# Two gated layers, token mixing then stick-breaking attention, with RMS norms

A Trainium2 kernel in Tile, and a series of changes to it. Each change is traced through the code, then its result is given.

Each large product is cut into 512-column blocks. Weights arrive by DMA, `cut` splits them into high and low `F32R` parts, and `terms` adds three matmuls per plane into PSUM banks of `ps_acc`. A `Pair` treats two column blocks at once: `head` and `body` use a seven-product scheme for the first planes, and `column` adds the planes in `rest`. Evacuations run on the scalar and vector engines, and most transposes and the attention steps sit in `queue`, from which `tick` and `drain` take them in order. SBUF pools share slots by tag, and the framework derives every semaphore from the tiles that each instruction reads and writes. While `chain` is non-empty, `load` also fixes the issue order of the loads.

## The inputs

The reference program's inputs, by name, type and shape:

~~~text
x: float32 [1, 256, 2048]
norm_g: float32 [2, 2048]
a_w_in: float32 [1, 2048, 12288]
a_v_norm_g: float32 [1, 4096]
a_w_s: float32 [1, 16, 128, 128]
a_b_s: float32 [1, 16, 128]
a_w_out: float32 [1, 4096, 2048]
b_w_in: float32 [1, 2048, 8192]
b_w_out: float32 [1, 2048, 2048]
final_g: float32 [2048]
~~~

## The kernel

This version passes the check below.

~~~python
from contextlib import ExitStack
import concourse.bass as bass
import concourse.tile as tile
from concourse import mybir
from concourse.masks import make_identity
from concourse._compat import with_exitstack
F32 = mybir.dt.float32
F32R = mybir.dt.float32r
BF16 = mybir.dt.bfloat16
AF = mybir.ActivationFunctionType
ALU = mybir.AluOpType
P = 128
EPS = 1e-6
CB = 512
WARM = 9
KS_A = 4
KS_GU = 4
KS_B = 4
KS_O = 4
KS_F = 4
@with_exitstack
def trunk_kernel(ctx: ExitStack, tc: tile.TileContext, x, xt, gcols, wst, a_w_in, a_v_norm_g,
                 a_w_out, b_w_in, b_w_out, final_g, out):
    nc = tc.nc
    PSUM = bass.MemoryType.PSUM
    NT, D = x.shape[1], x.shape[2]
    S = NT * P
    W = a_w_out.shape[0]
    G = wst.shape[1]
    GD = W // G
    H = D // P
    KD = D // P
    NC = D // CB
    NV = W // CB
    TPB = CB // P
    GPB = CB // GD
    QS = float(P) ** -0.5
    const = ctx.enter_context(tc.tile_pool(name="const", bufs=1))
    big = ctx.enter_context(tc.tile_pool(name="big", bufs=1))
    wraw = ctx.enter_context(tc.tile_pool(name="wraw", bufs=3))
    wspl = ctx.enter_context(tc.tile_pool(name="wspl", bufs=5))
    sraw = ctx.enter_context(tc.tile_pool(name="sraw", bufs=1))
    jk = ctx.enter_context(tc.tile_pool(name="jk", bufs=2))
    ps_acc = ctx.enter_context(tc.tile_pool(name="ps_acc", bufs=5, space=PSUM))
    ps_ms = ctx.enter_context(tc.tile_pool(name="ps_ms", bufs=3, space=PSUM))
    ident = const.tile([P, P], F32, name="ident")
    make_identity(nc, ident)
    half = const.tile([P, NT], F32, name="half")
    nc.vector.memset(half, -0.5)
    tbl = const.tile([P, NT], F32, name="tbl")
    nc.scalar.activation(tbl, half, AF.Gelu_apprx_tanh)
    warm = jk.tile([P, CB], BF16, tag="junk", name="warm")
    nc.vector.memset(warm, 0.0)
    for i in range(WARM):
        wps = ps_acc.tile([P, CB], F32, tag="acc", name=f"wps{i}")
        nc.tensor.matmul(wps, warm[:, 0:P], warm, start=True, stop=True)
    NG = 2 * KD
    cols = const.tile([P, NG + G], F32, name="cols")
    nc.scalar.dma_start(cols, gcols)
    ssq = const.tile([P, NT, 3, NV], F32, name="ssq")
    def f(ap):
        return ap.bitcast(F32)
    def rstd(idx, nparts, n, name):
        tot = const.tile([P, NT], F32, name=f"{name}_tot")
        nc.vector.tensor_reduce(tot, ssq[:, :, idx, 0:nparts], axis=mybir.AxisListType.X, op=ALU.add)
        ms = const.tile([P, NT], F32, name=f"{name}_ms")
        nc.vector.tensor_scalar(ms, tot, 1.0 / n, EPS, op0=ALU.mult, op1=ALU.add)
        r = const.tile([P, NT], F32, name=f"{name}_r")
        nc.gpsimd.tensor_tensor(r, ms, half, op=ALU.pow)
        return r
    def squares(h, c, layer, n):
        for t in range(NT):
            junk = jk.tile([P, CB], BF16, tag="junk", name=f"junk{layer}_{c}_{t}")
            nc.scalar.activation(junk[:, 0:n], h[:, t, c * CB:c * CB + n], AF.Square,
                                 accum_out=ssq[:, t, layer, c:c + 1])
    def cut(raw, n, name, by=2):
        hi = wspl.tile([P, 2, CB], F32R, tag="hi", name=f"{name}_hi")
        lo = wspl.tile([P, 2, CB], F32R, tag="lo", name=f"{name}_lo")
        for i in range(0, n, by):
            sl = slice(i, min(i + by, n))
            nc.scalar.copy(hi[:, sl], raw[:, sl])
            nc.vector.tensor_sub(lo[:, sl], raw[:, sl], f(hi[:, sl]))
        return hi, lo
    def terms(acc, lh, ll, hi, lo, first, last):
        nc.tensor.matmul(acc, lh, hi, start=first, stop=False, skip_group_check=True)
        nc.tensor.matmul(acc, lh, lo, start=False, stop=False, skip_group_check=True)
        nc.tensor.matmul(acc, ll, hi, start=False, stop=last, skip_group_check=True)
    class Left:
        def __init__(self, hi, lo):
            self.hi, self.lo, self.s, self.ks = hi, lo, None, 0
        def part(self, k, t):
            sl = slice(t * P, (t + 1) * P)
            return self.hi[:, k, sl], self.lo[:, k, sl]
        def sums(self, ks, out, name):
            for k0 in range(0, ks, 4):
                n = min(4, ks - k0)
                full = []
                for i in range(2):
                    sl = slice(i * ks + k0, i * ks + k0 + n)
                    fl = sraw.tile([P, 4, S], F32, tag=f"b1{i + 1}_1", name=f"{name}_full{i}{k0}")
                    nc.vector.tensor_add(fl[:, 0:n], f(self.hi[:, sl, :]), f(self.lo[:, sl, :]))
                    full.append(fl)
                a11, a12 = full[0][:, 0:n, 0:P], full[1][:, 0:n, 0:P]
                a21, a22 = full[0][:, 0:n, P:S], full[1][:, 0:n, P:S]
                sm = [sraw.tile([P, 2, 4, P], F32, tag=f"b2{i + 1}_1", name=f"{name}_sm{i}{k0}") for i in range(2)]
                s1, s2, s3, s4 = sm[0][:, 0, 0:n], sm[0][:, 1, 0:n], sm[1][:, 0, 0:n], sm[1][:, 1, 0:n]
                nc.vector.tensor_sub(s1, a21, a22)
                nc.vector.tensor_sub(s3, a21, a11)
                nc.vector.tensor_sub(s2, a11, s1)
                nc.vector.tensor_sub(s4, a12, s2)
                for i, si in enumerate((s1, s2, s3, s4)):
                    o = out[:, :, i, k0:k0 + n]
                    nc.scalar.copy(o[:, 0], si)
                    nc.vector.tensor_sub(o[:, 1], si, f(o[:, 0]))
            self.s, self.ks = out, ks
        def sums_of(self, y, ks, out, name):
            a11, a12 = y[0][:, :, 0:P], y[1][:, :, 0:P]
            a21, a22 = y[0][:, :, P:S], y[1][:, :, P:S]
            s1, s2, s3, s4 = (jk.tile([P, ks, P], F32, tag=f"sg{i % 2}", name=f"{name}_{i}") for i in range(4))
            nc.vector.tensor_sub(s1, a21, a22)
            nc.vector.tensor_sub(s2, a11, s1)
            nc.vector.tensor_sub(s3, a21, a11)
            nc.vector.tensor_sub(s4, a12, s2)
            for i, si in enumerate((s1, s2, s3, s4)):
                o = out[:, :, i, 0:ks]
                nc.scalar.copy(o[:, 0], si)
                nc.vector.tensor_sub(o[:, 1], si, f(o[:, 0]))
            self.s, self.ks = out, ks
        def sum_part(self, i, k):
            return self.s[:, 0, i, k, :], self.s[:, 1, i, k, :]
    queue, wait = [], [0]
    def tick(n):
        wait[0] -= n
        if wait[0] <= 0 and queue:
            wait[0], work = queue.pop(0)
            work()
    def drain():
        while queue:
            queue.pop(0)[1]()
    NOSYNC = mybir.DependencyInfo(mybir.DependencyClass.NoSync, mybir.DependencyReason.DATA)
    chain = [None]
    def ins_of(x):
        return x.ins if hasattr(x, "ins") else x
    def load(out, in_):
        ins = ins_of(nc.sync.dma_start(out, in_))
        if chain:
            if chain[0] is not None:
                tc.add_manual_dep(ins, chain[0], NOSYNC, reason="order of loads")
            chain[0] = ins.name
    class Pair:
        def __init__(self, src, left, nk, name, ks, evac, mid=None):
            self.src, self.left, self.name, self.ks = src, left, name, ks
            self.evac, self.mid = evac, mid
            self.rest = [k for k in range(nk) if k >= 2 * left.ks or k % left.ks >= ks]
            self.groups = [(k, min(2, ks - k)) for k in range(0, ks, 2)]
        def bank(self, nm):
            return ps_acc.tile([P, CB], F32, tag="acc", name=f"{self.name}_{nm}")
        def load(self, i, j):
            tiles = []
            for g, (k, n) in enumerate(self.groups):
                raw = sraw.tile([P, n, CB], F32, tag=f"b{i + 1}{j + 1}_{g}", name=f"{self.name}_b{i}{j}_{g}")
                load(raw, self.src(i * self.left.ks + k, n, j))
                tiles.append(raw)
            return tiles
        def block(self, b, part, acc, nm, first=False):
            for g, (k0, n) in enumerate(self.groups):
                hi, lo = cut(b[g], n, f"{self.name}_{nm}{g}")
                for kk in range(n):
                    k = k0 + kk
                    lh, ll = part(k)
                    terms(acc, lh, ll, hi[:, kk, :], lo[:, kk, :], first and k == 0, k == self.ks - 1)
                tick(1)
                yield
        def minus(self, into, b0, b1):
            for g in range(len(self.groups)):
                nc.vector.tensor_sub(into[g], b0[g], b1[g])
        def plus(self, into, i, j):
            for g, (k, n) in enumerate(self.groups):
                adds.append(nc.gpsimd.dma_start(into[g], self.src(i * self.left.ks + k, n, j), accum_op=ALU.add))
        def head(self):
            left = self.left
            self.b11, self.b12 = self.load(0, 0), self.load(0, 1)
            self.a = self.bank("a")
            yield from self.block(self.b11, lambda k: left.part(k, 0), self.a, "p1", True)
            self.b22 = self.load(1, 1)
            self.minus(self.b11, self.b12, self.b11)
            self.plus(self.b12, 1, 1)
            self.e = self.bank("e")
            yield from self.block(self.b11, lambda k: left.sum_part(0, k), self.e, "p5", True)
            self.b21 = self.load(1, 0)
            for g in range(len(self.groups)):
                nc.vector.tensor_add(self.b11[g], self.b22[g], self.b11[g])
        def body(self):
            left, off = self.left, self.left.ks
            b11, b12, b22, b21 = self.b11, self.b12, self.b22, self.b21
            def block(*args):
                for _ in self.block(*args):
                    pass
            a, e = self.a, self.e
            b = self.bank("b")
            nc.scalar.copy(b, a)
            es = jk.tile([P, CB], F32, tag="es", bufs=1, name=f"{self.name}_es")
            nc.scalar.copy(es, e)
            block(b11, lambda k: left.sum_part(1, k), b, "p6")
            c = self.bank("c")
            nc.scalar.copy(c, b)
            block(b21, lambda k: left.part(off + k, 0), a, "p2")
            self.last_dve = nc.vector.tensor_add(b, b, es)
            block(b12, lambda k: left.sum_part(2, k), c, "p7")
            d = self.bank("d")
            self.last_act = nc.scalar.copy(d, c)
            self.minus(b11, b21, b11)
            block(b22, lambda k: left.sum_part(3, k), b, "p3")
            block(b11, lambda k: left.part(off + k, 1), d, "p4")
            nc.vector.tensor_add(c, c, es)
            self.banks = ((a, d), (b, c))
            if self.mid is not None:
                self.mid(self)
            for _ in self.column(0):
                pass
        def column(self, j):
            left, banks = self.left, self.banks[j]
            for i in range(0, len(self.rest), 2):
                ks = self.rest[i:i + 2]
                raw = wraw.tile([P, 2, CB], F32, tag="raw", name=f"{self.name}_{j}{ks[0]}_raw")
                if ks[1] == ks[0] + 1:
                    load(raw, self.src(ks[0], 2, j))
                else:
                    for kk in range(2):
                        load(raw[:, kk:kk + 1], self.src(ks[kk], 1, j))
                hi, lo = cut(raw, 2, f"{self.name}_{j}{ks[0]}")
                for kk in range(2):
                    for t in range(NT):
                        lh, ll = left.part(ks[kk], t)
                        terms(banks[t], lh, ll, hi[:, kk, :], lo[:, kk, :], False, ks[kk] == self.rest[-1])
                if ks[1] == self.rest[-1]:
                    for t in range(NT):
                        self.evac(j, t, banks[t])
                tick(2)
                yield
    adds, pending = [], []
    def run(pair):
        tail = pending.pop() if pending else iter(())
        for _ in pair.head():
            next(tail, None)
        flush(tail)
        pair.body()
        pending.append(pair.column(1))
    def flush(tail=None):
        for _ in tail if tail is not None else (pending.pop() if pending else ()):
            pass
    def product(src, left, ks, name, evac, before=None):
        banks = [ps_acc.tile([P, CB], F32, tag="acc", name=f"{name}_acc{t}") for t in range(NT)]
        for k0 in ks[::2]:
            if before is not None:
                before(k0)
            raw = wraw.tile([P, 2, CB], F32, tag="raw", name=f"{name}_{k0}_raw")
            nc.sync.dma_start(raw, src(k0, 2))
            hi, lo = cut(raw, 2, f"{name}_{k0}")
            for kk in range(2):
                for t in range(NT):
                    lh, ll = left.part(k0 + kk, t)
                    terms(banks[t], lh, ll, hi[:, kk, :], lo[:, kk, :], k0 + kk == ks[0], k0 + kk == ks[-1])
            if k0 == ks[-2]:
                for t in range(NT):
                    evac(t, banks[t])
            tick(2)
            yield
    def columns(w, c0, c1):
        w3 = w.rearrange("(k p) n -> p k n", p=P)
        def src(k0, n, j):
            n0 = (c0, c1)[j]
            return w3[:, k0:k0 + n, n0:n0 + CB]
        return src
    def block_of(w, n0, n):
        w3 = w.rearrange("(k p) n -> p k n", p=P)
        return lambda k0, m: w3[:, k0:k0 + m, n0:n0 + n]
    def transposed(pt, get):
        for j in range(2):
            for t in range(NT):
                nc.tensor.transpose(pt[:, j, t * P:(t + 1) * P], get(j, t), ident)
    def home(tag, shape, dtype, name):
        return big.tile(shape, dtype, tag=tag, name=name)
    x_hi = home("x_hi", [P, KD, S], F32R, "x0_hi")
    x_lo = home("x_lo", [P, KD, S], F32R, "x0_lo")
    left = Left(x_hi, x_lo)
    vs_ = [home(f"v{i}", [P, NT, W // 2], F32, f"v{i}") for i in range(2)]
    def v_of(t, c0, n):
        i, c = divmod(c0, W // 2)
        return vs_[i][:, t, c:c + n]
    XC = 4
    raws = ("b11_0", "b12_0", "b22_0", "b21_0")
    w4 = a_w_in.rearrange("(k p) (c n) -> p k c n", p=P, n=CB)
    xr = []
    def load_x(i):
        xr.append(sraw.tile([P, XC, S], F32, tag=raws[i], name=f"xr{i}"))
        if i > 0:
            load(xr[i], xt[:, i * XC:(i + 1) * XC, :])
    hc = []
    def load_h(c):
        hc.append(sraw.tile([P, NT, CB], F32, tag=("b11_1", "b12_1", "b21_1", "b22_1")[c], name=f"h0_{c}"))
        load(hc[c], x[:, :, c * CB:(c + 1) * CB])
    def square(i):
        c, t = divmod(i, NT)
        junk = jk.tile([P, CB], BF16, tag="junk", name=f"junk0_{c}_{t}")
        nc.scalar.activation(junk, hc[c][:, t, :], AF.Square, accum_out=ssq[:, t, 0, c:c + 1])
    def split_x(k):
        g = cols[:, k:k + 1]
        xk = xr[k // XC][:, k % XC, :]
        nc.scalar.activation(x_hi[:, k, :], xk, AF.Identity, scale=g)
        nc.vector.scalar_tensor_tensor(x_lo[:, k, :], xk, g, f(x_hi[:, k, :]), op0=ALU.mult, op1=ALU.subtract)
    def evac_v(b, t, bank):
        vs = v_of(t, b * CB, CB)
        nc.scalar.activation(vs, bank, AF.Gelu_apprx_tanh, scale=r1[:, t:t + 1])
        junk = jk.tile([P, CB], BF16, tag="junk", name=f"junkv{b}_{t}")
        nc.scalar.activation(junk, vs, AF.Square, accum_out=ssq[:, t, 1, b:b + 1])
    banks = [[ps_acc.tile([P, CB], F32, tag="acc", name=f"v0_acc{t}{j}") for t in range(NT)] for j in range(2)]
    beyond = {2: lambda: load_x(1), 3: lambda: load_x(2), 4: lambda: load_h(0), 5: lambda: load_x(3),
              6: lambda: load_h(1), 7: lambda: load_h(2)}
    for k in range(KD // 2):
        raw = wraw.tile([P, 2, CB], F32, tag="raw", name=f"v0_{k}_raw")
        if k == 0:
            load_x(0)
            load(xr[0][:, 0:1, :], xt[:, 0:1, :])
            for j in range(2):
                load(raw[:, j], w4[:, k, NV + j, :])
        else:
            if k < XC:
                load(xr[0][:, k:k + 1, :], xt[:, k:k + 1, :])
            load(raw, w4[:, k, NV:NV + 2, :])
        if k in beyond:
            beyond[k]()
        split_x(k)
        hi, lo = cut(raw, 2, f"v0_{k}", by=1 if k == 0 else 2)
        if k >= 6:
            square(k - 6)
        for j in range(2):
            for t in range(NT):
                lh, ll = left.part(k, t)
                terms(banks[j][t], lh, ll, hi[:, j, :], lo[:, j, :], k == 0, False)
    def v_pair0(b):
        p = Pair(columns(a_w_in, W + b * CB, W + (b + 1) * CB), left, KD, f"v{b}", KS_A,
                 lambda j, t, bank: evac_v(b + j, t, bank))
        return p
    p0 = v_pair0(0)
    p0.banks, p0.rest = banks, list(range(KD // 2, KD))
    col = p0.column(0)
    for i in range(KD // 4):
        for k in range(2):
            split_x(KD // 2 + 2 * i + k)
        if i == KD // 4 - 1:
            r1 = rstd(0, NC, D, "n0")
        next(col)
        if i == 0:
            load_h(3)
        if i < 3:
            square(2 + 2 * i)
            square(3 + 2 * i)
    left.sums(max(KS_A, KS_GU), home("xs", [P, 2, 4, max(KS_A, KS_GU), P], F32R, "xs0"), "s0")
    pending.append(p0.column(1))
    for b in range(2, NV, 2):
        run(v_pair0(b))
        chain.clear()
    yc = {}
    def make_yT(k2, tile_):
        yc[k2] = tile_
        pt = ps_ms.tile([P, 2, S], F32, tag="ms", name=f"yT{k2}")
        transposed(pt, lambda j, t: v_of(t, (k2 * 2 + j) * P, P))
        nc.scalar.copy(tile_[:, 0], pt)
        nc.vector.tensor_sub(tile_[:, 1], pt, f(tile_[:, 0]))
    def make_yTs(k2, tag, name):
        all_ = home(tag, [P, 4, 2, 2, S], F32R, name)
        for i in range(4):
            make_yT(k2 + i, all_[:, i])
            yield
    l0 = ctx.enter_context(ExitStack())
    py = l0.enter_context(tc.tile_pool(name="py", bufs=1))
    def yc3(k2):
        return py.tile([P, 2, 2, S], F32R, tag="yc3", bufs=2, name=f"yc3_{k2}")
    with ExitStack() as lg:
        pa = lg.enter_context(tc.tile_pool(name="pa", bufs=1))
        pb = lg.enter_context(tc.tile_pool(name="pb", bufs=2))
        mixed = {}
        rv = None
        def mixing(b, pair):
            vg = pa.tile([P, CB], F32, tag="vg", name=f"vg{b}")
            ws = pb.tile([P, GPB, P], F32, tag="ws", name=f"ws{b}")
            with tc.issue_after(ins_of(adds[-1])):
                nc.gpsimd.dma_start(vg, a_v_norm_g[0:1, b * CB:(b + 1) * CB].to_broadcast([P, CB]))
                nc.gpsimd.dma_start(ws, wst[:, b * GPB:(b + 1) * GPB, :])
            wh = pb.tile([P, GPB, P], F32R, tag="wh", name=f"wh{b}")
            wl = pb.tile([P, GPB, P], F32R, tag="wl", name=f"wl{b}")
            with tc.issue_after(ins_of(pair.last_act)), tc.issue_after(ins_of(pair.last_dve)):
                nc.gpsimd.affine_select(ws, ws, pattern=[[0, GPB], [1, P]], compare_op=ALU.is_ge, fill=0.0,
                                        base=0, channel_multiplier=-1)
                nc.scalar.copy(wh, ws)
                nc.vector.tensor_sub(wl, ws, f(wh))
            mixed[b] = []
            for t in range(NT):
                vh = pb.tile([P, CB], F32R, tag="vh", name=f"vh{b}_{t}")
                vl = pb.tile([P, CB], F32R, tag="vl", name=f"vl{b}_{t}")
                vs = v_of(t, b * CB, CB)
                nc.scalar.activation(vh, vs, AF.Identity, scale=rv[:, t:t + 1])
                nc.vector.scalar_tensor_tensor(vl, vs, rv[:, t:t + 1], f(vh), op0=ALU.mult, op1=ALU.subtract)
                mp = ps_ms.tile([P, CB], F32, tag="ms", name=f"mix{b}_{t}")
                for j in range(GPB):
                    o = mp[:, j * GD:(j + 1) * GD]
                    sl = slice(j * GD, (j + 1) * GD)
                    nc.tensor.matmul(o, wh[:, j, :], vh[:, sl], start=True, stop=False)
                    nc.tensor.matmul(o, wh[:, j, :], vl[:, sl], start=False, stop=False)
                    nc.tensor.matmul(o, wl[:, j, :], vh[:, sl], start=False, stop=True)
                ym = pa.tile([P, CB], F32, tag=f"ym{t}", name=f"ym{b}_{t}")
                nc.vector.tensor_mul(ym, mp, vg)
                mixed[b].append(ym)
        def evac_gu(b, j, t, bank):
            ym = mixed[b][t]
            if j == 0:
                sg = jk.tile([P, CB], F32, tag=f"sg{t}", name=f"sg{b}_{t}")
                nc.scalar.activation(sg, bank, AF.Silu, scale=r1[:, t:t + 1])
                for i in range(GPB):
                    g = b * GPB + i
                    sl = slice(i * GD, (i + 1) * GD)
                    nc.vector.scalar_tensor_tensor(ym[:, sl], ym[:, sl], cols[:, NG + g:NG + g + 1], sg[:, sl],
                                                   op0=ALU.add, op1=ALU.mult)
            else:
                y = v_of(t, b * CB, CB)
                nc.scalar.activation(y, bank, AF.Gelu_apprx_tanh, scale=r1[:, t:t + 1])
                nc.vector.tensor_mul(y, y, ym)
        def mid_gu(b, pair):
            nonlocal rv
            if rv is None:
                rv = rstd(1, NV, W, "nv")
            mixing(b, pair)
            if b == NV - 1:
                flush(make_yTs(0, "xs", "yc0"))
                for k2 in (12, 13):
                    make_yT(k2, yc3(k2))
        for b in range(NV):
            run(Pair(columns(a_w_in, 2 * W + b * CB, b * CB), left, KD, f"gu{b}", KS_GU,
                     lambda j, t, bank, b=b: evac_gu(b, j, t, bank), mid=lambda pair, b=b: mid_gu(b, pair)))
        flush()
    hs = ctx.enter_context(tc.tile_pool(name="hs", bufs=1, space=bass.MemoryType.DRAM)).tile([P, NT, D], F32, name="hs")
    po = l0.enter_context(tc.tile_pool(name="po", bufs=1))
    KY = W // P
    class YLeft(Left):
        def part(self, k, t):
            sl = slice(t * P, (t + 1) * P)
            return yc[k // 2][:, 0, k % 2, sl], yc[k // 2][:, 1, k % 2, sl]
        def ready(self):
            full = [sraw.tile([P, KS_O, S], F32, tag=f"b21_{i}", name=f"so_full{i}") for i in range(2)]
            for i in range(2):
                for k2 in range(KS_O // 2):
                    y = yc[i * KS_O // 2 + k2]
                    nc.vector.tensor_add(full[i][:, 2 * k2:2 * k2 + 2], f(y[:, 0]), f(y[:, 1]))
            self.sums_of(full, KS_O, home("v1", [P, 2, 4, KS_O, P], F32R, "so"), "so_sm")
    class HLeft(Left):
        def part(self, k, t):
            sl = slice(t * P, (t + 1) * P)
            i, k = divmod(k, KD // 2)
            return x1[i][:, 0, k, sl], x1[i][:, 1, k, sl]
    yl0, left1 = YLeft(None, None), HLeft(None, None)
    hb, x1 = {}, {}
    def load_hb(c):
        hb[c] = po.tile([P, NT, CB], F32, tag="h", bufs=3, name=f"h{c}")
        nc.sync.dma_start(hb[c], x[:, :, c * CB:(c + 1) * CB])
    def add_h(c, t, bank):
        nc.vector.tensor_add(hb[c][:, t, :], bank, hb[c][:, t, :])
    def done_h(c):
        for t in range(NT):
            junk = jk.tile([P, CB], BF16, tag="junk", name=f"junk2_{c}_{t}")
            nc.scalar.activation(junk, hb[c][:, t, :], AF.Square, accum_out=ssq[:, t, 2, c:c + 1])
        nc.scalar.dma_start(hs[:, :, c * CB:(c + 1) * CB], hb[c])
        for k2 in range(c * TPB // 2, (c + 1) * TPB // 2):
            queue.append((2, lambda k2=k2: make_hT(k2)))
    def make_hT(k2):
        i = k2 // (KD // 4)
        if i not in x1:
            x1[i] = home(f"v{i}", [P, 2, KD // 2, S], F32R, f"x1_{i}")
        pt = ps_ms.tile([P, 2, S], F32, tag="ms", name=f"hT{k2}")
        c, e = divmod(k2, TPB // 2)
        transposed(pt, lambda j, t: hb[c][:, t, (e * 2 + j) * P:(e * 2 + j + 1) * P])
        for j in range(2):
            k = k2 * 2 + j
            g = cols[:, KD + k:KD + k + 1]
            o = x1[i][:, :, k % (KD // 2), :]
            nc.scalar.activation(o[:, 0, :], pt[:, j, :], AF.Identity, scale=g)
            nc.vector.scalar_tensor_tensor(o[:, 1, :], pt[:, j, :], g, f(o[:, 0, :]),
                                           op0=ALU.mult, op1=ALU.subtract)
    def beside_o0(k0):
        if k0 == rest[0]:
            load_hb(0)
            load_hb(1)
        if k0 == rest[12]:
            yl0.ready()
        next(turns, None)
        next(turns, None)
    def turn_y():
        yield from make_yTs(4, "x_hi", "yc1")
        yield from make_yTs(8, "x_lo", "yc2")
        for k2 in (14, 15):
            make_yT(k2, po.tile([P, 2, 2, S], F32R, tag=f"yc3_{k2}", name=f"yc3_{k2}"))
            yield
    turns = turn_y()
    def evac_pair0(pair):
        for j in range(2):
            for t in range(NT):
                add_h(j, t, pair.banks[j][t])
        done_h(0)
    def o_pair(c, evac, mid):
        return Pair(columns(a_w_out, c * CB, (c + 1) * CB), yl0, KY, f"o{c}", KS_O, evac, mid=mid)
    def plain(c, ks, before=None):
        return product(block_of(a_w_out, c * CB, CB), yl0, ks, f"op{c}", lambda t, bank: add_h(c, t, bank), before)
    def evac_o(j, t, bank):
        add_h(2 + j, t, bank)
        if t == NT - 1:
            done_h(2 + j)
    def mid_o2(pair):
        load_hb(3)
        queue.append((1, lambda: left1_sums()))
    def left1_sums():
        left1.hi, left1.lo = x1[0][:, 0], x1[0][:, 1]
        left1.sums(KS_B, home("xs", [P, 2, 4, KS_B, P], F32R, "xs1"), "s1")
    rest = list(range(2 * KS_O, KY))
    g = plain(0, rest[16:20] + rest[:16] + rest[20:], beside_o0)
    for _ in range(8):
        next(g)
    p = o_pair(0, None, evac_pair0)
    p.rest = []
    for _ in p.head():
        next(g)
    flush(g)
    p.body()
    load_hb(2)
    g = plain(1, rest)
    for _ in range(8):
        next(g)
    p = o_pair(2, evac_o, mid_o2)
    for _ in p.head():
        next(g)
    flush(g)
    done_h(1)
    p.body()
    tail = p.column(1)
    while len(queue) > TPB // 2:
        queue.pop(0)[1]()
    p = Pair(columns(b_w_in, 0, D), left1, KD, "qk0", KS_B, lambda j, t, bank: evac_qk(0, j, t, bank),
             mid=lambda pair: drain())
    for _ in range(8):
        next(tail)
    drain()
    for _ in p.head():
        next(tail)
    flush(tail)
    l0.close()
    r2 = rstd(2, NC, D, "n1")
    r2q = const.tile([P, NT], F32, name="r2q")
    nc.vector.tensor_scalar_mul(r2q, r2, QS)
    yf = home("x_hi", [P, H, S], F32, "yf")
    l1 = ctx.enter_context(ExitStack())
    pd = l1.enter_context(tc.tile_pool(name="pd", bufs=1))
    scr = pd.tile([P, 2, P], F32, tag="az", name="scr")
    nu = pd.tile([P, P], F32R, name="nu")
    nc.gpsimd.memset(scr, -1.0)
    mones = pd.tile([P, P], F32R, name="mones")
    nc.vector.tensor_copy(mones, scr[:, 0, :])
    scr2 = pd.tile([P, P], F32, tag="sh", name="scr2")
    nc.gpsimd.affine_select(scr2, scr[:, 0, :], pattern=[[-1, P]], compare_op=ALU.is_ge, fill=0.0,
                            base=0, channel_multiplier=1)
    nc.vector.tensor_copy(nu, scr2)
    keep = pd.tile([P, 2, P], F32, name="keep")
    nc.vector.memset(keep, 1.0)
    def causal(ap):
        nc.gpsimd.affine_select(ap, ap, pattern=[[0, 2], [1, P]], compare_op=ALU.is_gt, fill=0.0,
                                base=0, channel_multiplier=-1)
    causal(keep)
    parts = {}
    def evac_qk(hg, j, t, bank):
        nm, r = (("q", r2q), ("k", r2))[j]
        sb = parts[nm, t] = jk.tile([P, CB], F32, tag=f"sg{t}", name=f"{nm}{hg}_{t}")
        nc.scalar.activation(sb, bank, AF.Identity, scale=r[:, t:t + 1])
        if t == 0:
            return
        sbs = parts[nm, 0], sb
        def turn(k2):
            if j == 0 and k2 == 0:
                parts["s"] = home("x_lo", [P, 6, TPB, P], F32R, f"qks{hg}")
            if k2 == 0:
                parts[nm, "full"] = pd.tile([P, TPB, P], F32, tag=f"{nm}f", name=f"{nm}f{hg}")
            sp, full = parts["s"], parts[nm, "full"]
            if j == 0:
                hi, lo = (sp[:, 2 * i:2 * i + 2].rearrange("p a e t -> p (a e t)")
                          .rearrange("p (e t) -> p e t", t=S) for i in range(2))
            else:
                hi, lo = sp[:, 4], sp[:, 5]
            parts[nm, "of", hg] = full, hi, lo
            pt = ps_ms.tile([P, 2, S], F32, tag="ms", name=f"{nm}Tp{hg}_{k2}")
            transposed(pt, lambda i, t: sbs[t][:, (k2 * 2 + i) * P:(k2 * 2 + i + 1) * P])
            sl = slice(k2 * 2, k2 * 2 + 2)
            n = S if j == 0 else P
            nc.scalar.copy(hi[:, sl, :], pt[:, :, 0:n])
            nc.vector.tensor_sub(lo[:, sl, :], pt[:, :, 0:n], f(hi[:, sl, :]))
            nc.vector.tensor_copy(full[:, sl, :], pt[:, :, P:S])
        for k2 in range(TPB // 2):
            queue.append((1, lambda k2=k2: turn(k2)))
        if j == 1 and hg % 2 == 1:
            heads(hg)
    def evac_v1(hg, t, bank):
        if t == 0:
            vh = pd.tile([P, CB], F32R, tag="vh", bufs=2, name=f"bvh{hg}")
            vl = pd.tile([P, CB], F32R, tag="vl", bufs=2, name=f"bvl{hg}")
            nc.scalar.activation(vh, bank, AF.Identity, scale=r2[:, 0:1])
            nc.vector.scalar_tensor_tensor(vl, bank, r2[:, 0:1], f(vh), op0=ALU.mult, op1=ALU.subtract)
            parts["v", hg] = None, vh, vl
        else:
            vf = pd.tile([P, CB], F32, tag="vf", bufs=2, name=f"bvf{hg}")
            nc.scalar.activation(vf, bank, AF.Identity, scale=r2[:, 1:2])
            parts["v", hg] = (vf,) + parts["v", hg][1:]
            if hg % 2 == 0:
                heads(hg)
    SA = 2 * S
    SB = 2 * P
    def attention(hg, pr):
        n = f"{hg}_{pr}"
        qf, qh, ql = parts["q", "of", hg]
        kf, kh, kl = parts["k", "of", hg]
        vf, vh, vl = parts["v", hg]
        A = ps_ms.tile([P, 2, S], F32, tag="ms", name=f"zA{n}")
        Bt = ps_ms.tile([P, 2, P], F32, tag="ms", name=f"zB{n}")
        for j in range(2):
            e = pr * 2 + j
            nc.tensor.matmul(A[:, j, :], kh[:, e, 0:P], qh[:, e, :], start=(j == 0), stop=False,
                             skip_group_check=True)
            nc.tensor.matmul(A[:, j, :], kh[:, e, 0:P], ql[:, e, :], start=False, stop=False,
                             skip_group_check=True)
            nc.tensor.matmul(A[:, j, :], kl[:, e, 0:P], qh[:, e, :], start=False, stop=True,
                             skip_group_check=True)
            nc.tensor.matmul(Bt[:, j, :], kf[:, e, :], qf[:, e, :], start=(j == 0), stop=True,
                             skip_group_check=True)
        az = pd.tile([P, SA + SB], F32, tag="az", name=f"az{n}")
        nc.scalar.activation(az[:, 0:SA], A.rearrange("p j t -> p (j t)"), AF.Abs)
        nc.scalar.activation(az[:, SA:], Bt.rearrange("p j t -> p (j t)"), AF.Abs)
        nc.scalar.activation(az, az, AF.Exp, scale=-1.0)
        nc.scalar.activation(az, az, AF.Ln, bias=1.0)
        sp = az
        spA = sp[:, 0:SA].rearrange("p (j t) -> p j t", j=2)
        spB = sp[:, SA:].rearrange("p (j t) -> p j t", j=2)
        nc.vector.scalar_tensor_tensor(sp[:, 0:SA], A.rearrange("p j t -> p (j t)"), 0.0, az[:, 0:SA],
                                       op0=ALU.max, op1=ALU.add)
        nc.vector.scalar_tensor_tensor(sp[:, SA:], Bt.rearrange("p j t -> p (j t)"), 0.0, az[:, SA:],
                                       op0=ALU.max, op1=ALU.add)
        nc.vector.tensor_mul(spA[:, :, 0:P], spA[:, :, 0:P], keep)
        nc.vector.tensor_mul(spB, spB, keep)
        sh = pd.tile([P, SA + SB], F32R, tag="sh", name=f"sh{n}")
        sl = pd.tile([P, SA + SB], F32R, tag="sl", name=f"sl{n}")
        nc.scalar.copy(sh, sp)
        nc.vector.tensor_sub(sl, sp, f(sh))
        yield
        for part in (sh, sl):
            nc.tensor.matmul(A.rearrange("p j t -> p (j t)"), nu, part[:, 0:SA], start=False, stop=True,
                             skip_group_check=True)
            nc.tensor.matmul(A[:, :, P:S], mones, part[:, SA:], start=False, stop=True,
                             skip_group_check=True)
            nc.tensor.matmul(Bt.rearrange("p j t -> p (j t)"), nu, part[:, SA:], start=False, stop=True,
                             skip_group_check=True)
        a = pd.tile([P, SA + SB], F32, tag="az", name=f"a{n}")
        aA = a[:, 0:SA].rearrange("p (j t) -> p j t", j=2)
        aB = a[:, SA:].rearrange("p (j t) -> p j t", j=2)
        nc.scalar.activation(a[:, 0:SA], A.rearrange("p j t -> p (j t)"), AF.Exp)
        nc.scalar.activation(a[:, SA:], Bt.rearrange("p j t -> p (j t)"), AF.Exp)
        causal(aA[:, :, 0:P])
        causal(aB)
        ah = pd.tile([P, 2, S], F32R, tag="sh", name=f"ah{n}")
        al = pd.tile([P, 2, S], F32R, tag="sl", name=f"al{n}")
        nc.scalar.copy(ah, aA)
        nc.vector.tensor_sub(al, aA, f(ah))
        yield
        O = ps_ms.tile([P, 2, S], F32, tag="ms", name=f"O{n}")
        for j in range(2):
            e = pr * 2 + j
            cs = slice(e * P, (e + 1) * P)
            nc.tensor.matmul(O[:, j, :], vh[:, cs], ah[:, j, :], start=(j == 0), stop=False,
                             skip_group_check=True)
            nc.tensor.matmul(O[:, j, :], vl[:, cs], ah[:, j, :], start=False, stop=False,
                             skip_group_check=True)
            nc.tensor.matmul(O[:, j, :], vh[:, cs], al[:, j, :], start=False, stop=False,
                             skip_group_check=True)
            nc.tensor.matmul(O[:, j, P:S], vf[:, cs], aB[:, j, :], start=False, stop=True,
                             skip_group_check=True)
        e0 = hg * TPB + pr * 2
        nc.vector.tensor_copy(yf[:, e0:e0 + 2, :], O)
    def heads(hg):
        def steps():
            for pr in range(TPB // 2):
                yield from attention(hg, pr)
            yield
        it = steps()
        for i in range(2 * 2 + 1):
            queue.append((4, lambda: next(it)))
        if hg == H // TPB - 1:
            queue.append((1, gates_next))
    def qk_pair(hg):
        return Pair(columns(b_w_in, hg * CB, D + hg * CB), left1, KD, f"qk{hg}", KS_B,
                    lambda j, t, bank: evac_qk(hg, j, t, bank))
    def v_pair(hg):
        return Pair(columns(b_w_in, 2 * D + hg * CB, 2 * D + (hg + 1) * CB), left1, KD, f"bv{hg}", KS_B,
                    lambda j, t, bank: evac_v1(hg + j, t, bank))
    l2 = ctx.enter_context(ExitStack())
    pe = y_hi = y_lo = None
    gates = {}
    def gates_next():
        nonlocal pe, y_hi, y_lo
        l1.close()
        pe = l2.enter_context(tc.tile_pool(name="pe", bufs=1))
        y_hi = home("x_lo", [P, H, S], F32R, "y_hi")
        y_lo = pe.tile([P, H, S], F32R, name="y_lo")
    def evac_g(hg, t, bank):
        sg = gates[t] = jk.tile([P, CB], F32, tag=f"sg{t}", name=f"bsg{hg}_{t}")
        nc.scalar.activation(sg, bank, AF.Silu, scale=r2[:, t:t + 1])
        if t == 0:
            return
        sgs = dict(gates)
        def turn(k2):
            pt = ps_ms.tile([P, 2, S], F32, tag="ms", name=f"gT{hg}_{k2}")
            transposed(pt, lambda j, t: sgs[t][:, (k2 * 2 + j) * P:(k2 * 2 + j + 1) * P])
            e0 = hg * TPB + k2 * 2
            sl = slice(e0, e0 + 2)
            nc.vector.tensor_mul(yf[:, sl, :], pt, yf[:, sl, :])
            nc.scalar.copy(y_hi[:, sl, :], yf[:, sl, :])
            nc.vector.tensor_sub(y_lo[:, sl, :], yf[:, sl, :], f(y_hi[:, sl, :]))
        for k2 in range(TPB // 2):
            queue.append((1, lambda k2=k2: turn(k2)))
    p.body()
    pending.append(p.column(1))
    run(v_pair(0))
    run(qk_pair(1))
    run(qk_pair(2))
    run(v_pair(2))
    run(qk_pair(3))
    yl = Left(None, None)
    for hg in (0, 2):
        run(Pair(columns(b_w_in, 3 * D + hg * CB, 3 * D + (hg + 1) * CB), left1, KD, f"bg{hg}", KS_B,
                 lambda j, t, bank, hg=hg: evac_g(hg + j, t, bank)))
    flush()
    h = gf = None
    sqf = const.tile([P, NT, NC], F32, name="sqf")
    def part_of(t, c):
        return h[:, t, c * CB:(c + 1) * CB]
    def finish(c, t, acc):
        hb = part_of(t, c)
        nc.vector.tensor_add(hb, acc, hb)
        square_f(c, t, hb)
        nc.vector.tensor_mul(hb, hb, gf[:, c * CB:(c + 1) * CB])
    def square_f(c, t, hb):
        junk = pe.tile([P, CB], BF16, tag="junk", bufs=2, name=f"junkf{c}_{t}")
        nc.scalar.activation(junk, hb, AF.Square, accum_out=sqf[:, t, c:c + 1])
    def beside_f0(k0):
        nonlocal h, gf
        if k0 == 0:
            yl.hi, yl.lo = y_hi, y_lo
        elif k0 == 4:
            gf = pe.tile([P, D], F32, name="gf")
            nc.gpsimd.dma_start(gf, final_g.rearrange("(o d) -> o d", o=1).to_broadcast([P, D]))
            h = home("v0", [P, NT, D], F32, "h2")
            for c in range(NC):
                nc.sync.dma_start(h[:, :, c * CB:(c + 1) * CB], hs[:, :, c * CB:(c + 1) * CB])
        elif k0 == 8:
            drain()
        elif k0 == 10:
            yl.sums_of((yf[:, 0:KS_F], yf[:, KS_F:2 * KS_F]), KS_F, home("xs", [P, 2, 4, KS_F, P], F32R, "ys"), "ys_sm")
    def known(t):
        tot = const.tile([P, 1], F32, name=f"nf_tot{t}")
        nc.vector.tensor_reduce(tot, sqf[:, t, 0:NC - 1], axis=mybir.AxisListType.X, op=ALU.add)
        pre = const.tile([P, 1], F32, name=f"nf_pre{t}")
        nc.vector.tensor_scalar(pre, tot, 1.0 / D, EPS, op0=ALU.mult, op1=ALU.add)
        return pre
    def store(t, pre, acc):
        ms = const.tile([P, 1], F32, name=f"nf_ms{t}")
        nc.vector.tensor_scalar(ms, sqf[:, t, NC - 1:NC], 1.0 / D, pre, op0=ALU.mult, op1=ALU.add)
        r = const.tile([P, 1], F32, name=f"nf_r{t}")
        nc.gpsimd.tensor_tensor(r, ms, half[:, 0:1], op=ALU.pow)
        for c in range(NC):
            hb = part_of(t, c)
            if c in (1, 2):
                nc.scalar.activation(hb, hb, AF.Identity, scale=r)
            elif c < NC - 1:
                nc.vector.tensor_scalar_mul(hb, hb, r)
            else:
                nc.vector.scalar_tensor_tensor(hb, acc, r, gf[:, c * CB:], op0=ALU.mult, op1=ALU.mult)
            (nc.sync if c % 2 == 0 else nc.scalar).dma_start(out[:, t, c * CB:(c + 1) * CB], hb)
    def mid_f(pair):
        src = block_of(b_w_out, D - CB, CB)
        for k0, tag in zip(pair.rest[::2], ("b21_0", "b21_1", "b12_0", "b12_1")):
            raw = sraw.tile([P, 2, CB], F32, tag=tag, name=f"fl_{k0}_raw")
            nc.sync.dma_start(raw, src(k0, 2))
            last.append(raw)
        for t in range(NT):
            bank = pair.banks[1][t]
            nc.vector.tensor_add(bank, bank, part_of(t, NC - 1))
    last = []
    flush(product(block_of(b_w_out, 0, CB), yl, list(range(H)), "f0", lambda t, bank: finish(0, t, bank), beside_f0))
    f1 = product(block_of(b_w_out, CB, CB), yl, list(range(H)), "f1", lambda t, bank: finish(1, t, bank))
    p = Pair(columns(b_w_out, 2 * CB, 3 * CB), yl, H, "f2", KS_F,
             lambda j, t, bank: finish(2, t, bank), mid=mid_f)
    for _ in range(4):
        next(f1)
    for _ in p.head():
        next(f1)
    flush(f1)
    p.body()
    last = [cut(raw, 2, f"fl_{i}") for i, raw in enumerate(last)]
    pre = [known(t) for t in range(NT)]
    for t in range(NT):
        acc = p.banks[1][t]
        for i, k in enumerate(p.rest):
            hi, lo = last[i // 2]
            lh, ll = yl.part(k, t)
            terms(acc, lh, ll, hi[:, i % 2, :], lo[:, i % 2, :], False, k == p.rest[-1])
        square_f(NC - 1, t, acc)
        store(t, pre[t], acc)
TCKW = {"schedule_with_timeline_sim": True}
_OUT = ((P, 2, 2048), "float32")
def kernel(x, norm_g, a_w_in, a_v_norm_g, a_w_s, a_b_s, a_w_out, b_w_in, b_w_out, final_g):
    import numpy as np
    import concourse.bacc as bacc
    from concourse.bass_utils import run_bass_kernel_spmd
    x, norm_g, a_w_s, a_b_s = (np.asarray(a) for a in (x, norm_g, a_w_s, a_b_s))
    d = x.shape[2]
    laid = {
        "x": x[0].reshape(2, P, d).transpose(1, 0, 2),
        "xt": x[0].T.reshape(d // P, P, 2 * P).transpose(1, 0, 2),
        "gcols": np.concatenate([norm_g.reshape(-1, P), a_b_s[0]]).T,
        "wst": a_w_s[0].transpose(2, 0, 1),
        "a_w_in": a_w_in[0], "a_v_norm_g": a_v_norm_g, "a_w_out": a_w_out[0],
        "b_w_in": b_w_in[0], "b_w_out": b_w_out[0], "final_g": final_g,
    }
    nc = bacc.Bacc("TRN2", target_bir_lowering=False, num_devices=1)
    arrays, args = {}, []
    for name, a in laid.items():
        a = np.ascontiguousarray(a)
        arrays[f"in_{name}"] = a
        args.append(nc.dram_tensor(f"in_{name}", a.shape, mybir.dt.from_np(a.dtype), kind="ExternalInput").ap())
    args.append(nc.dram_tensor("out_0", _OUT[0], mybir.dt.from_np(np.dtype(_OUT[1])), kind="ExternalOutput").ap())
    with tile.TileContext(nc, **TCKW) as tc:
        trunk_kernel(tc, *args)
    r = run_bass_kernel_spmd(nc, [arrays], core_ids=[0])
    return r.results[0]["out_0"].transpose(1, 0, 2).reshape(1, 2 * P, d)
~~~

## The check

Each version is built for the chip and then run in the instruction-level simulator with its race detector on. The run must end, and the outputs must be finite and agree with the reference within bounds. A version can fail by a data race (a PSUM bank conflict among them), a semaphore race, a deadlock, NaN or inf, wrong values, a read of memory that it has not written, or a refusal by the build. The simulator fills memory that was never written with NaN and refuses most reads of bytes that still belong to an earlier tile. Tile gives a tile its slot at its first write; tiles of one tag take their slots in the order in which the code first writes them, while other ready work may be reordered; a deadlock over slots is found when the kernel is built.

## Change 1, to the kernel above

~~~diff
--- before.py
+++ after.py
@@ -11,13 +11,15 @@
 ALU = mybir.AluOpType
 P = 128
 EPS = 1e-6
+NEVER = -1e30
 CB = 512
 WARM = 9
 KS_A = 4
 KS_GU = 4
-KS_B = 4
+KS_B = 5
 KS_O = 4
 KS_F = 4
+HALVES = (0, 1, 2, 3, 8), (4, 5, 6, 7, 9)
 @with_exitstack
 def trunk_kernel(ctx: ExitStack, tc: tile.TileContext, x, xt, gcols, wst, a_w_in, a_v_norm_g,
                  a_w_out, b_w_in, b_w_out, final_g, out):
@@ -49,7 +51,7 @@
     nc.vector.memset(half, -0.5)
     tbl = const.tile([P, NT], F32, name="tbl")
     nc.scalar.activation(tbl, half, AF.Gelu_apprx_tanh)
-    warm = jk.tile([P, CB], BF16, tag="junk", name="warm")
+    warm = jk.tile([P, CB], BF16, tag="junk", bufs=1, name="warm")
     nc.vector.memset(warm, 0.0)
     for i in range(WARM):
         wps = ps_acc.tile([P, CB], F32, tag="acc", name=f"wps{i}")
@@ -70,9 +72,10 @@
         return r
     def squares(h, c, layer, n):
         for t in range(NT):
-            junk = jk.tile([P, CB], BF16, tag="junk", name=f"junk{layer}_{c}_{t}")
+            junk = jk.tile([P, CB], BF16, tag="junk", bufs=1, name=f"junk{layer}_{c}_{t}")
             nc.scalar.activation(junk[:, 0:n], h[:, t, c * CB:c * CB + n], AF.Square,
                                  accum_out=ssq[:, t, layer, c:c + 1])
+    low = [None]
     def cut(raw, n, name, by=2):
         hi = wspl.tile([P, 2, CB], F32R, tag="hi", name=f"{name}_hi")
         lo = wspl.tile([P, 2, CB], F32R, tag="lo", name=f"{name}_lo")
~~~

The change raises KS_B from 4 to 5, gives two of the junk tiles bufs=1, and adds the names NEVER, HALVES and low, which nothing reads. Two things are to be checked: whether the slices that left1.sums takes with KS_B lie inside x1[0], and whether the third group of sraw tags and the larger xs tile fit in SBUF beside the other pools.

`left1.hi` is `x1[0][:, 0]`, and `x1[0]` is `[P, 2, KD // 2, S]`, so it holds planes 0 to 7. With `ks` 5, `slice(i * ks + k0, i * ks + k0 + n)` for `i` 1 names planes 5 to 8 at `k0` 0 and plane 9 at `k0` 4. Planes 8 and 9 lie outside `x1[0]`. That is a fault, but `left1_sums` stands far behind the first loop.

The groups of `qk0` become (0, 2), (2, 2), (4, 1). This adds four `sraw` tags of 512 × 4 = 2 KiB, and `xs` grows from 16 to 20 KiB. Those 12 KiB are also asked for after the first loop.

The pool `jk` is opened with `bufs=2`. `warm` is the first tile of tag `junk` and now asks for `bufs=1`. All tiles of a tag share one set of slots. In the first loop `if k >= 6:` reaches `square(k - 6)`, whose unchanged `junk` request takes the pool's 2. One tag is thus asked for 1 slot and for 2, and the build stops there at `k` 6.

Verdict: the build refuses it.

Result: the version was refused by the build.

~~~text
AssertionError: In a pool, same tags must have the same bufs, align_bytes and offset, but bufs 2 != 1 or align_bytes 32 != 32 or offset None != None for junk
  line 847, in kernel: trunk_kernel(tc, *args)
  line 339, in trunk_kernel: square(k - 6)
  line 308, in square: junk = jk.tile([P, CB], BF16, tag="junk", name=f"junk0_{c}_{t}")
~~~

## Change 2, to the kernel above

~~~diff
--- before.py
+++ after.py
@@ -73,13 +73,14 @@
             junk = jk.tile([P, CB], BF16, tag="junk", name=f"junk{layer}_{c}_{t}")
             nc.scalar.activation(junk[:, 0:n], h[:, t, c * CB:c * CB + n], AF.Square,
                                  accum_out=ssq[:, t, layer, c:c + 1])
+    low = [None]
     def cut(raw, n, name, by=2):
         hi = wspl.tile([P, 2, CB], F32R, tag="hi", name=f"{name}_hi")
         lo = wspl.tile([P, 2, CB], F32R, tag="lo", name=f"{name}_lo")
         for i in range(0, n, by):
             sl = slice(i, min(i + by, n))
             nc.scalar.copy(hi[:, sl], raw[:, sl])
-            nc.vector.tensor_sub(lo[:, sl], raw[:, sl], f(hi[:, sl]))
+            low[0] = nc.vector.tensor_sub(lo[:, sl], raw[:, sl], f(hi[:, sl]))
         return hi, lo
     def terms(acc, lh, ll, hi, lo, first, last):
         nc.tensor.matmul(acc, lh, hi, start=first, stop=False, skip_group_check=True)
@@ -179,9 +180,15 @@
                 adds.append(nc.gpsimd.dma_start(into[g], self.src(i * self.left.ks + k, n, j), accum_op=ALU.add))
         def head(self):
             left = self.left
-            self.b11, self.b12 = self.load(0, 0), self.load(0, 1)
+            self.b11 = self.load(0, 0)
+            late = chain and self.name == "v2"
+            if not late:
+                self.b12 = self.load(0, 1)
             self.a = self.bank("a")
-            yield from self.block(self.b11, lambda k: left.part(k, 0), self.a, "p1", True)
+            for g, _ in enumerate(self.block(self.b11, lambda k: left.part(k, 0), self.a, "p1", True)):
+                yield
+                if late and g == 0:
+                    self.b12 = self.load(0, 1)
             self.b22 = self.load(1, 1)
             self.minus(self.b11, self.b12, self.b11)
             self.plus(self.b12, 1, 1)
@@ -255,7 +262,7 @@
             if before is not None:
                 before(k0)
             raw = wraw.tile([P, 2, CB], F32, tag="raw", name=f"{name}_{k0}_raw")
-            nc.sync.dma_start(raw, src(k0, 2))
+            load(raw, src(k0, 2))
             hi, lo = cut(raw, 2, f"{name}_{k0}")
             for kk in range(2):
                 for t in range(NT):
@@ -638,8 +645,12 @@
                              skip_group_check=True)
         az = pd.tile([P, SA + SB], F32, tag="az", name=f"az{n}")
         nc.scalar.activation(az[:, 0:SA], A.rearrange("p j t -> p (j t)"), AF.Abs)
-        nc.scalar.activation(az[:, SA:], Bt.rearrange("p j t -> p (j t)"), AF.Abs)
-        nc.scalar.activation(az, az, AF.Exp, scale=-1.0)
+        last = nc.scalar.activation(az[:, SA:], Bt.rearrange("p j t -> p (j t)"), AF.Abs)
+        if n in ("0_0", "3_1"):
+            with tc.issue_after(ins_of(last)):
+                last = nc.scalar.preload_act_table_set("natural_log_exp_and_others")
+        with tc.issue_after(ins_of(last)):
+            nc.scalar.activation(az, az, AF.Exp, scale=-1.0)
         nc.scalar.activation(az, az, AF.Ln, bias=1.0)
         sp = az
         spA = sp[:, 0:SA].rearrange("p (j t) -> p j t", j=2)
@@ -738,6 +749,8 @@
     run(qk_pair(3))
     yl = Left(None, None)
     for hg in (0, 2):
+        if hg == 2:
+            chain.append(None)
         run(Pair(columns(b_w_in, 3 * D + hg * CB, 3 * D + (hg + 1) * CB), left1, KD, f"bg{hg}", KS_B,
                  lambda j, t, bank, hg=hg: evac_g(hg + j, t, bank)))
     flush()
@@ -757,16 +770,17 @@
         nonlocal h, gf
         if k0 == 0:
             yl.hi, yl.lo = y_hi, y_lo
-        elif k0 == 4:
-            gf = pe.tile([P, D], F32, name="gf")
-            nc.gpsimd.dma_start(gf, final_g.rearrange("(o d) -> o d", o=1).to_broadcast([P, D]))
-            h = home("v0", [P, NT, D], F32, "h2")
-            for c in range(NC):
-                nc.sync.dma_start(h[:, :, c * CB:(c + 1) * CB], hs[:, :, c * CB:(c + 1) * CB])
         elif k0 == 8:
             drain()
+            h = home("v0", [P, NT, D], F32, "h2")
+            load_h2(0)
+            gf = pe.tile([P, D], F32, name="gf")
+            with tc.issue_after(ins_of(low[0])):
+                nc.gpsimd.dma_start(gf, final_g.rearrange("(o d) -> o d", o=1).to_broadcast([P, D]))
         elif k0 == 10:
             yl.sums_of((yf[:, 0:KS_F], yf[:, KS_F:2 * KS_F]), KS_F, home("xs", [P, 2, 4, KS_F, P], F32R, "ys"), "ys_sm")
+    def load_h2(c):
+        load(h[:, :, c * CB:(c + 1) * CB], hs[:, :, c * CB:(c + 1) * CB])
     def known(t):
         tot = const.tile([P, 1], F32, name=f"nf_tot{t}")
         nc.vector.tensor_reduce(tot, sqf[:, t, 0:NC - 1], axis=mybir.AxisListType.X, op=ALU.add)
@@ -791,14 +805,15 @@
         src = block_of(b_w_out, D - CB, CB)
         for k0, tag in zip(pair.rest[::2], ("b21_0", "b21_1", "b12_0", "b12_1")):
             raw = sraw.tile([P, 2, CB], F32, tag=tag, name=f"fl_{k0}_raw")
-            nc.sync.dma_start(raw, src(k0, 2))
+            load(raw, src(k0, 2))
             last.append(raw)
         for t in range(NT):
             bank = pair.banks[1][t]
             nc.vector.tensor_add(bank, bank, part_of(t, NC - 1))
     last = []
     flush(product(block_of(b_w_out, 0, CB), yl, list(range(H)), "f0", lambda t, bank: finish(0, t, bank), beside_f0))
-    f1 = product(block_of(b_w_out, CB, CB), yl, list(range(H)), "f1", lambda t, bank: finish(1, t, bank))
+    f1 = product(block_of(b_w_out, CB, CB), yl, list(range(H)), "f1", lambda t, bank: finish(1, t, bank),
+                 lambda k0: load_h2(1 + k0 // 4) if k0 in (0, 4, 8) else None)
     p = Pair(columns(b_w_out, 2 * CB, 3 * CB), yl, H, "f2", KS_F,
              lambda j, t, bank: finish(2, t, bank), mid=mid_f)
     for _ in range(4):
~~~

The change routes more loads through load and its chain, reopened at bg2, moves the v2 load of b12, the gf load and the column loads of h, and preloads an activation table set. Two things are to be checked: whether no chained load waits for a slot that only work fed by a later load frees, and whether each column of h is loaded before finish or mid_f reads it.

`load` ties each load to `chain[0]`, the load before it in the code. A circle therefore needs a slot whose last reader stands later in the code than the load taking it. For `v2`, `b12_0` and `b12_1` were last held by `xr[1]`, read by `split_x` 4 to 7, and by a full tile of `left.sums`; both precede `run`. The moved load still precedes `minus`. From `bg2` on, a pair's `sraw` tiles have their last readers in `body` ahead of `mid`, and each raw tile is read by its own `cut`. `h` takes tag `v0` from `x1[0]`, last read by p4 of `bg2`. Every reader stands earlier, so no circle closes.

`load_h2(0)` and the `gf` load stand at `k0` 8 of f0, and `finish(0, t, bank)` at `k0` 14. `f1` calls `load_h2(1 + k0 // 4)` at 0, 4 and 8, for columns 1, 2 and 3, and finishes column 1 at `k0` 14. Its eight steps, 4 plus 4 beside `p.head()`, all precede `p.body()`, which holds `mid_f` on column 3 and `finish` on column 2. Each column is loaded before its reader. The table preload takes no tile, and the `issue_after` blocks keep it between the second Abs and Exp on the scalar queue.

Verdict: it passes the check.

Result: the version passed the check.

## Change 3, on top of change 2

~~~diff
--- before.py
+++ after.py
@@ -645,12 +645,8 @@
                              skip_group_check=True)
         az = pd.tile([P, SA + SB], F32, tag="az", name=f"az{n}")
         nc.scalar.activation(az[:, 0:SA], A.rearrange("p j t -> p (j t)"), AF.Abs)
-        last = nc.scalar.activation(az[:, SA:], Bt.rearrange("p j t -> p (j t)"), AF.Abs)
-        if n in ("0_0", "3_1"):
-            with tc.issue_after(ins_of(last)):
-                last = nc.scalar.preload_act_table_set("natural_log_exp_and_others")
-        with tc.issue_after(ins_of(last)):
-            nc.scalar.activation(az, az, AF.Exp, scale=-1.0)
+        nc.scalar.activation(az[:, SA:], Bt.rearrange("p j t -> p (j t)"), AF.Abs)
+        nc.scalar.activation(az, az, AF.Exp, scale=-1.0)
         nc.scalar.activation(az, az, AF.Ln, bias=1.0)
         sp = az
         spA = sp[:, 0:SA].rearrange("p (j t) -> p j t", j=2)
~~~

The change removes the two preload_act_table_set calls in attention and the issue_after blocks around them and the Exp activation. Two things are to be checked: whether a table set that holds Exp, and then Ln, is active when each activation runs, and whether Exp on az still follows both Abs activations that write az.

`attention` runs for 4 head groups times `TPB // 2` = 2 pairs. Each pass issues Abs twice, Exp, Ln, and later Exp twice, all through `nc.scalar.activation`. The Trainium skill, on the page "ScalarE: Activation LUTs", states that a pass of the compiler back end puts a table load before every activation that needs one, and lists one set holding both exp and ln. The removed calls stood in two of the eight passes, and affected where a load is made. Exp and Ln still get a set that holds them.

`SA` is 2 × 256 = 512 and `SB` is 256. The first Abs writes `az[:, 0:SA]`, the second writes `az[:, SA:]`, and `nc.scalar.activation(az, az, AF.Exp, scale=-1.0)` reads all 768 columns. Both writes overlap that read on one tile, so the framework records two read-after-write dependencies and makes Exp wait for both. The removed `issue_after` blocks added only queue-order edges beside these. Ln reads what Exp wrote and is held in the same way. The local `last` had no reader outside the removed lines.

Verdict: it passes the check.

Result: the version passed the check.

## Change 4, on top of change 2

~~~diff
--- before.py
+++ after.py
@@ -812,8 +812,7 @@
             nc.vector.tensor_add(bank, bank, part_of(t, NC - 1))
     last = []
     flush(product(block_of(b_w_out, 0, CB), yl, list(range(H)), "f0", lambda t, bank: finish(0, t, bank), beside_f0))
-    f1 = product(block_of(b_w_out, CB, CB), yl, list(range(H)), "f1", lambda t, bank: finish(1, t, bank),
-                 lambda k0: load_h2(1 + k0 // 4) if k0 in (0, 4, 8) else None)
+    f1 = product(block_of(b_w_out, CB, CB), yl, list(range(H)), "f1", lambda t, bank: finish(1, t, bank))
     p = Pair(columns(b_w_out, 2 * CB, 3 * CB), yl, H, "f2", KS_F,
              lambda j, t, bank: finish(2, t, bank), mid=mid_f)
     for _ in range(4):
~~~

The change drops the argument of the f1 product that calls load_h2 at k0 of 0, 4 and 8. Two things are to be checked: whether every column of h is loaded from hs before finish, mid_f or store reads it, and whether the chain in load still orders the f1 and f2 weight loads without one waiting for a slot that a later load must free.

At `k0` 8, `h = home("v0", [P, NT, D], F32, "h2")` is followed by `load_h2(0)`, the first write of `h`. It takes the one slot of tag `v0` after `x1[0]`; both tiles are 16 KiB a partition. The dropped argument held the calls for columns 1, 2 and 3, so only column 0 is loaded.

`finish` reads before it writes: `nc.vector.tensor_add(hb, acc, hb)`. For `c` 1 and `t` 0, `hb` is bytes 2048 to 4095 of the slot, last written as planes 2 and 3 of the high half of `x1[0]`. `f1` reaches this `finish` at its `k0` 14. `mid_f` on column 3 and `finish` on column 2 have the same fault, but stand later in the code, inside `p.body()`.

The chain loses three links. `f1` keeps eight raw loads, each read by its own `cut`, and the `sraw` tiles of f2 take slots whose `bg2` readers stand earlier, so no circle closes there. The simulator refuses the read of column 1, because those bytes still belong to `x1[0]`; a chip would add them in place of the residual.

Verdict: it reads memory that it has not written, or goes out of bounds.

Result: the version read memory that it had not written, or went out of bounds.

~~~text
RuntimeError: Attempt to read data for sbuf tensor h2_9292 (id: 1734) accessed memory that's potentially conflicting with
  - x1_0_5042 (line 290, id: 969)
~~~

## Change 5, on top of change 2

~~~diff
--- before.py
+++ after.py
@@ -180,15 +180,9 @@
                 adds.append(nc.gpsimd.dma_start(into[g], self.src(i * self.left.ks + k, n, j), accum_op=ALU.add))
         def head(self):
             left = self.left
-            self.b11 = self.load(0, 0)
-            late = chain and self.name == "v2"
-            if not late:
-                self.b12 = self.load(0, 1)
+            self.b11, self.b12 = self.load(0, 0), self.load(0, 1)
             self.a = self.bank("a")
-            for g, _ in enumerate(self.block(self.b11, lambda k: left.part(k, 0), self.a, "p1", True)):
-                yield
-                if late and g == 0:
-                    self.b12 = self.load(0, 1)
+            yield from self.block(self.b11, lambda k: left.part(k, 0), self.a, "p1", True)
             self.b22 = self.load(1, 1)
             self.minus(self.b11, self.b12, self.b11)
             self.plus(self.b12, 1, 1)
~~~

The change makes head load b11 and b12 together for every Pair, v2 included, and yield straight from the p1 block. Two things are to be checked: whether the chained b12 loads of v2 wait only for slots whose readers need no later load, and whether head still yields in step with p0.column(1) so that b12 is filled before minus reads it.

The groups of `v2` are (0, 2) and (2, 2), so two `b12` loads now stand directly behind the two `b11` loads, ahead of the first raw load of `p0.column(1)`. Tag `b12_0` was held by `xr[1]`, read by `split_x` for planes 4 to 7. Tag `b12_1` was held by `hc[1]`, read by `square` 2 and 3, and then by the second full tile of `left.sums`, read by the `tensor_sub` lines for `s1` and `s4`. `sums` uses planes 0 to 7, which come from `xr[0]` and `xr[1]`. Every load behind those readers stands earlier in the code, so the `b12` loads wait for nothing that a later load feeds.

`block` yields once per group: two yields in p1 and two in p5. `run` takes one step of the tail per yield, and `p0.rest` is 8 to 15, four steps of two planes, so the counts match. Both `b12` loads precede `self.minus(self.b11, self.b12, self.b11)`, which reads those tiles and therefore waits for the DMAs. `plus` writes `b12` after that read. Pairs of any other name already loaded in this order.

Verdict: it passes the check.

Result: the version passed the check.

## Change 6, to the kernel above

~~~diff
--- before.py
+++ after.py
@@ -638,18 +638,18 @@
                              skip_group_check=True)
         az = pd.tile([P, SA + SB], F32, tag="az", name=f"az{n}")
         nc.scalar.activation(az[:, 0:SA], A.rearrange("p j t -> p (j t)"), AF.Abs)
-        nc.scalar.activation(az[:, SA:], Bt.rearrange("p j t -> p (j t)"), AF.Abs)
-        nc.scalar.activation(az, az, AF.Exp, scale=-1.0)
+        last = nc.scalar.activation(az[:, SA:], Bt.rearrange("p j t -> p (j t)"), AF.Abs)
+        if n in ("0_0", "3_1"):
+            with tc.issue_after(ins_of(last)):
+                last = nc.scalar.preload_act_table_set("natural_log_exp_and_others")
+        with tc.issue_after(ins_of(last)):
+            nc.scalar.activation(az, az, AF.Exp, scale=-1.0)
         nc.scalar.activation(az, az, AF.Ln, bias=1.0)
         sp = az
-        spA = sp[:, 0:SA].rearrange("p (j t) -> p j t", j=2)
-        spB = sp[:, SA:].rearrange("p (j t) -> p j t", j=2)
         nc.vector.scalar_tensor_tensor(sp[:, 0:SA], A.rearrange("p j t -> p (j t)"), 0.0, az[:, 0:SA],
                                        op0=ALU.max, op1=ALU.add)
         nc.vector.scalar_tensor_tensor(sp[:, SA:], Bt.rearrange("p j t -> p (j t)"), 0.0, az[:, SA:],
                                        op0=ALU.max, op1=ALU.add)
-        nc.vector.tensor_mul(spA[:, :, 0:P], spA[:, :, 0:P], keep)
-        nc.vector.tensor_mul(spB, spB, keep)
         sh = pd.tile([P, SA + SB], F32R, tag="sh", name=f"sh{n}")
         sl = pd.tile([P, SA + SB], F32R, tag="sl", name=f"sl{n}")
         nc.scalar.copy(sh, sp)
@@ -667,8 +667,6 @@
         aB = a[:, SA:].rearrange("p (j t) -> p j t", j=2)
         nc.scalar.activation(a[:, 0:SA], A.rearrange("p j t -> p (j t)"), AF.Exp)
         nc.scalar.activation(a[:, SA:], Bt.rearrange("p j t -> p (j t)"), AF.Exp)
-        causal(aA[:, :, 0:P])
-        causal(aB)
         ah = pd.tile([P, 2, S], F32R, tag="sh", name=f"ah{n}")
         al = pd.tile([P, 2, S], F32R, tag="sl", name=f"al{n}")
         nc.scalar.copy(ah, aA)
@@ -687,7 +685,7 @@
             nc.tensor.matmul(O[:, j, P:S], vf[:, cs], aB[:, j, :], start=False, stop=True,
                              skip_group_check=True)
         e0 = hg * TPB + pr * 2
-        nc.vector.tensor_copy(yf[:, e0:e0 + 2, :], O)
+        nc.scalar.copy(yf[:, e0:e0 + 2, :], O)
     def heads(hg):
         def steps():
             for pr in range(TPB // 2):
@@ -714,7 +712,7 @@
         y_hi = home("x_lo", [P, H, S], F32R, "y_hi")
         y_lo = pe.tile([P, H, S], F32R, name="y_lo")
     def evac_g(hg, t, bank):
-        sg = gates[t] = jk.tile([P, CB], F32, tag=f"sg{t}", name=f"bsg{hg}_{t}")
+        sg = gates[t] = jk.tile([P, CB], F32, tag=f"sg{t}", bufs=1, name=f"bsg{hg}_{t}")
         nc.scalar.activation(sg, bank, AF.Silu, scale=r2[:, t:t + 1])
         if t == 0:
             return
~~~

The change adds table preloads in attention, removes the keep multiplies and both causal calls on a, copies O on the scalar engine, and gives the sg tiles of evac_g bufs=1. Two things are to be checked: whether the masked positions of sp and a are zero when the matmuls read their splits, and whether each sg slot's transposes precede the next evac_g write to its tag.

`causal(keep)` leaves ones where `t > p` and zeros elsewhere, so the removed multiplies cleared 128 × 129 / 2 = 8256 positions of each diagonal block. Without them `sp` there is max(z, 0) + ln(1 + exp(-|z|)), which is positive, and the splits `sh` and `sl` carry it into the matmuls with `nu`. Without the two `causal` calls, `a` there is an exponential, also positive, and it enters `O`. The masked positions are not zero. This is a fault of values, which the build does not check.

The tag of `evac_g` is `sg0` or `sg1` in pool `jk`, opened with `bufs=2`. `evac_gu` and `evac_qk` ask for the same tags without a count, so each tag has two slots. `bg0` ends its `column(0)` with `self.evac(j, t, banks[t])`, which calls `evac_g` with `t` 0. Its tile asks tag `sg0` for `bufs=1`.

All tiles of a tag share one set of slots, and the set of `sg0` was fixed at 2 in the first layer. The request for 1 is refused while the kernel is being built, before any order of transposes and writes matters and before any value is computed.

Verdict: the build refuses it.

Result: the version was refused by the build.

~~~text
AssertionError: In a pool, same tags must have the same bufs, align_bytes and offset, but bufs 1 != 2 or align_bytes 32 != 32 or offset None != None for sg0
  line 219, in body: for _ in self.column(0):
  line 238, in column: self.evac(j, t, banks[t])
  line 740, in <lambda>: lambda j, t, bank, hg=hg: evac_g(hg + j, t, bank)))
  line 715, in evac_g: sg = gates[t] = jk.tile([P, CB], F32, tag=f"sg{t}", bufs=1, name=f"bsg{hg}_{t}")
~~~
